# A change to a kernel

A Trainium2 kernel in Tile for eight cores. Each change is traced through the code before it is run; then its result is given, and at the end why.

## The inputs

From the reference program:

~~~python
D_MODEL = 1024
BATCH = 1
SEQ = 256
DEPTH = 1
HG_HEADS = 8
HG_DK = 128
HG_DV = 128
HG_WIDTH = HG_HEADS * HG_DK
HG_VWIDTH = HG_HEADS * HG_DV
HG_CHUNK = 64
NORM_EPS = 1e-5
RW_HEAD = 64
RW_HEADS = D_MODEL // RW_HEAD
RW_WIDTH = RW_HEADS * RW_HEAD
DECAY_LORA = 64
AAA_LORA = 64
MV_LORA = 32
GATE_LORA = 128
RW_LN_EPS = 64e-5
RW_SPLITS = (RW_WIDTH, RW_WIDTH, RW_WIDTH, DECAY_LORA, DECAY_LORA, AAA_LORA, GATE_LORA)
RW_COLS = 3 * RW_WIDTH + 2 * DECAY_LORA + AAA_LORA + GATE_LORA
IN_SPLITS = (HG_WIDTH, HG_WIDTH, HG_WIDTH, HG_VWIDTH, HG_VWIDTH, RW_COLS, D_MODEL, D_MODEL)
IN_COLS = 3 * HG_WIDTH + 2 * HG_VWIDTH + RW_COLS + 2 * D_MODEL
N_EXPERTS = 32
TOP_K = 4
D_EXPERT = D_MODEL
SWIGLU_ALPHA = 1.702
SWIGLU_LIMIT = 7.0
MOE_BLOCK = 256
DN_ALPHA = (2 * DEPTH) ** 0.25
DN_BETA = (8 * DEPTH) ** -0.25
kernel_name = 'hgrn2_rwkv7_gated_moe_deepnorm_encoder'
~~~

The reference program's inputs, by name, type and shape, before any split over the cores:

~~~text
x: bfloat16 [1, 256, 1024]
w_in: bfloat16 [1, 1024, 10560]
hg_lb_logits: bfloat16 [1, 1024]
hg_norm_w: bfloat16 [1, 128]
rw_mu: bfloat16 [1, 3392]
rw_w0: bfloat16 [1, 2, 1024]
rw_w_up: bfloat16 [1, 2, 64, 1024]
rw_a0: bfloat16 [1, 1024]
rw_a_up: bfloat16 [1, 64, 1024]
rw_g_up: bfloat16 [1, 128, 1024]
rw_k_k: bfloat16 [1, 1024]
rw_k_a: bfloat16 [1, 1024]
rw_r_k: bfloat16 [1, 16, 64]
rw_lnx_w: bfloat16 [1, 1024]
rw_lnx_b: bfloat16 [1, 1024]
rw_v_down: bfloat16 [0, 1024, 32]
rw_v_up: bfloat16 [0, 32, 1024]
rw_v0: bfloat16 [0, 1024]
proj_a: bfloat16 [1, 1024, 1024]
proj_b: bfloat16 [1, 1024, 1024]
w_out: bfloat16 [1, 1024, 1024]
ln1_g: bfloat16 [1, 1024]
ln1_b: bfloat16 [1, 1024]
router_w: bfloat16 [1, 1024, 32]
router_b: bfloat16 [1, 32]
moe_w1: bfloat16 [1, 32, 1024, 2048]
moe_b1: bfloat16 [1, 32, 2048]
moe_w2: bfloat16 [1, 32, 1024, 1024]
moe_b2: bfloat16 [1, 32, 1024]
ln2_g: bfloat16 [1, 1024]
ln2_b: bfloat16 [1, 1024]
~~~

## The kernel

This version passes the check below. Parts that the changes do not touch are left out, as marked.

~~~python
import numpy as np
import ml_dtypes
import concourse.bass as bass
from concourse import mybir
BF = mybir.dt.bfloat16
F32 = mybir.dt.float32
ALU = mybir.AluOpType
ACTF = mybir.ActivationFunctionType
AX = mybir.AxisListType
GROUPS = [list(range(8))]
ALPHA = 2.0 ** 0.25
CDEC = float(np.exp(-0.5))
CAP = 56
SW = 64
FILL = 0
OFFS = {
    1: 177344, 2: 54272, 3: 147456, 4: 196288, 5: 49152, 6: 195392, 7: 193472, 8: 195776, 9: 71712, 10: 73760,
    11: 75808, 12: 77856, 13: 79904, 14: 81952, 15: 84000, 16: 86048, 17: 88096, 18: 90144, 19: 152768, 20:
    156864, 21: 160960, 22: 165056, 23: 185024, 24: 0, 25: 16384, 26: 32768, 27: 108032, 28: 110080, 29:
    118784, 30: 118272, 31: 197440, 32: 112128, 33: 145408, 34: 169664, 35: 98304, 36: 180928, 37: 197568, 38:
    197600, 39: 198624, 41: 58368, 46: 62464, 47: 65568, 48: 102400, 49: 68640, 52: 169728, 53: 211936, 54:
    196544, 55: 196576, 56: 196608, 59: 129024, 61: 53248, 63: 199648, 64: 188224, 65: 49152, 66: 200672, 67:
    145920, 68: 201696, 69: 194880, 71: 202720, 72: 55296, 73: 49152, 74: 62464, 75: 53248, 76: 203744, 77:
    169792, 78: 193856, 79: 146432, 81: 194368, 82: 192960, 83: 114176, 84: 122880, 85: 123904, 89: 49152, 90:
    105472, 91: 130048, 92: 131072, 93: 146944, 94: 204768, 95: 205792, 96: 206816, 97: 132096, 98: 116224,
    99: 49152, 100: 65536, 101: 81920, 102: 133120, 103: 116224, 104: 120832, 111: 169152, 113: 134144, 114:
    135168, 115: 136192, 116: 124928, 120: 137216, 123: 122880, 124: 124928, 125: 126976, 129: 107520, 130:
    126976, 131: 128000, 132: 138240, 133: 139264, 134: 140288, 135: 141312, 136: 142336, 137: 143360, 138:
    133120, 139: 144384, 142: 105472, 145: 106496, 148: 128000, 149: 107520, 150: 126976, 153: 128000, 156:
    133120, 159: 105472, 160: 138240, 161: 106496, 164: 105472, 167: 126976, 170: 128000, 171: 107520, 172:
    106496, 175: 128000, 178: 133120, 181: 105472, 182: 139648, 183: 126976, 186: 138240, 189: 105472, 190:
    139264, 191: 133120, 192: 139520, 193: 133120, 194: 126976, 199: 137216, 202: 128000, 203: 140288, 204:
    105472, 207: 107520, 209: 134144, 210: 139264, 211: 139776, 212: 126976, 213: 138240, 214: 102400, 217:
    102400, 218: 103424, 222: 107520, 224: 102400, 225: 104448, 226: 122880, 229: 102400, 234: 204768, 235:
    205280, 237: 205792, 239: 207840, 240: 208864, 241: 206304, 242: 197184, 244: 196672, 245: 204256, 246:
    182976, 249: 209888, 250: 210912, 254: 197600, 255: 199648, 256: 206816, 257: 114688, 262: 98304, 263:
    187072, 264: 207328, 265: 211936, 266: 204512, 267: 200672, 268: 198624, 270: 204544, 271: 204576, 272:
    204608, 273: 204640, 274: 201696, 275: 203744, 277: 202720, 279: 169152, 280: 169408, 281: 169280, 282:
    188096, 283: 114688, 284: 131072, 285: 169152, 286: 173248, 287: 178368, 289: 152768, 290: 164544, 291:
    156864, 292: 157888, 293: 157920, 294: 160448, 295: 160960, 296: 152768, 297: 177344, 298: 185024, 299:
    164608, 300: 188864, 301: 189888, 302: 190912, 303: 191936, 308: 157888, 310: 156864, 311: 158656, 312:
    159552, 313: 192960, 314: 193856, 315: 0, 321: 156864, 322: 158656, 323: 159552, 324: 193984, 325: 194880,
    326: 16384, 327: 156864, 328: 192960, 329: 157888, 330: 158016, 331: 164672, 337: 156864, 339: 187072,
    340: 193984, 341: 194880, 342: 195776, 343: 50176, 344: 49152, 348: 32768, 349: 50176, 350: 51072, 351:
    51968, 352: 52864, 354: 53760, 355: 32768, 357: 49152, 358: 50944, 359: 51840, 360: 52736, 361: 202720,
    362: 203744, 366: 49152, 367: 201696, 368: 200672, 369: 198624, 370: 199520, 372: 204768, 374: 49152, 375:
    188096, 376: 188992, 377: 195008, 378: 193984, 381: 0, 382: 80896, 383: 79872, 384: 98304, 385: 99200,
    386: 205792, 388: 206816, 391: 49152, 392: 0, 393: 16384, 394: 32768, 395: 164736, 396: 57344, 397: 69632,
    398: 196032, 399: 61440, 400: 65536, 406: 71680, 407: 207840, 408: 208864, 409: 209888, 410: 210912, 412:
    71680, 413: 197600, 414: 199648, 415: 198624, 416: 200672, 418: 71680, 419: 201696, 420: 202720, 421:
    187072, 422: 193984, 424: 71680, 425: 195008, 426: 188096, 427: 73728, 428: 74752, 430: 71680, 431: 75776,
    432: 76800, 433: 77824, 434: 78848, 436: 71680, 437: 79872, 438: 80896, 439: 98304, 440: 99328, 442:
    71680, 443: 100352, 444: 101376, 445: 102400, 446: 103424, 448: 71680, 449: 104448, 450: 105472, 451:
    106496, 452: 107520, 459: 108544, 461: 109568, 464: 110592, 466: 111616, 472: 71680, 473: 112640, 474:
    113664, 475: 189120, 476: 81920, 478: 71680, 479: 82944, 480: 83968, 481: 84992, 482: 86016, 484: 71680,
    485: 87040, 486: 88064, 487: 89088, 488: 90112, 490: 71680, 491: 91136, 492: 92160, 493: 93184, 494:
    94208, 496: 71680, 497: 95232, 498: 96256, 499: 97280, 500: 114688, 502: 71680, 503: 115712, 504: 116736,
    505: 117760, 506: 118784, 508: 71680, 509: 119808, 510: 120832, 511: 121856, 512: 122880, 514: 71680, 515:
    123904, 516: 124928, 517: 125952, 518: 126976, 525: 128000, 527: 129024, 530: 130048, 532: 192960, 538:
    71680, 539: 180928, 540: 181952, 541: 203744, 542: 152768, 544: 71680, 545: 153792, 546: 154816, 547:
    155840, 548: 160960, 550: 71680, 551: 161984, 552: 163008, 553: 177344, 554: 178368, 556: 71680, 557:
    179392, 558: 190144, 559: 131072, 560: 132096, 562: 71680, 563: 133120, 564: 134144, 565: 135168, 566:
    136192, 568: 71680, 569: 137216, 570: 138240, 571: 139264, 572: 140288, 574: 71680, 575: 141312, 576:
    142336, 577: 143360, 578: 144384, 580: 71680, 581: 145408, 582: 146432, 583: 205792, 584: 185024, 591:
    186048, 593: 191168, 596: 206816, 598: 208864, 604: 71680, 605: 207840, 606: 209888, 607: 210912, 608:
    199648, 610: 71680, 611: 197600, 612: 198624, 613: 200672, 614: 202720, 616: 71680, 617: 201696, 618:
    187072, 619: 193984, 620: 188096, 622: 71680, 623: 195008, 624: 73728, 625: 74752, 626: 76800, 628: 71680,
    629: 75776, 630: 77824, 631: 78848, 632: 80896, 634: 71680, 635: 79872, 636: 98304, 637: 99328, 638:
    101376, 640: 71680, 641: 100352, 642: 102400, 643: 103424, 644: 105472, 646: 71680, 647: 104448, 648:
    106496, 649: 107520, 650: 108544, 657: 109568, 659: 110592, 662: 111616, 664: 113664, 666: 164032, 667:
    211936, 668: 164992, 669: 112640, 670: 189120, 672: 165024, 673: 196544, 674: 196576, 675: 196608, 676:
    81920}
REC = None
_S8 = ("core_a", "core_b", "hbm")
def input_shard_spec():
    return {
        "rw_w0": (None, None, _S8),
        "rw_w_up": (None, None, None, _S8),
        "rw_a0": (None, _S8),
        "rw_a_up": (None, None, _S8),
        "rw_g_up": (None, None, _S8),
        "rw_k_k": (None, _S8),
        "rw_k_a": (None, _S8),
        "rw_r_k": (None, _S8, None),
        "rw_lnx_w": (None, _S8),
        "rw_lnx_b": (None, _S8),
        "proj_a": (None, None, _S8),
        "proj_b": (None, None, _S8),
        "w_out": (None, _S8, None),
        "moe_w1": (None, _S8, None, None),
        "moe_b1": (None, _S8, None),
        "moe_w2": (None, _S8, None, None),
    }
def _consts():
    p = np.arange(128)
    cols = {}
    cols["ident"] = np.eye(128)
    same64 = (p[:, None] // 64 == p[None, :] // 64).astype(np.float64)
    cols["J"] = same64
    cols["J64"] = same64 / 64.0
    cols["C64"] = np.eye(128) - same64 / 64.0
    cols["ones128"] = np.full((128, 128), 1.0 / 128)
    j = (p % 64)[:, None]
    t = np.arange(64)[None, :]
    c2 = np.zeros((128, 2, 2, 64))
    c2[:, 0, 0] = j < t
    c2[:, 0, 1] = j <= t
    c2[:, 1, 0] = j > t
    c2[:, 1, 1] = j >= t
    cols["C2"] = c2.reshape(128, -1)
    tt, jj = (p % 64)[:, None], np.arange(64)[None, :]
    for h in (1, 2, 4, 8, 16, 32):
        same = tt // (2 * h) == jj // (2 * h)
        fw = same & (tt % (2 * h) >= h) & (jj % (2 * h) < h)
        bw = same & (tt % (2 * h) < h) & (jj % (2 * h) >= h)
        cols[f"L{h}"] = np.stack([fw, bw], 1).reshape(128, -1)
    cols["L1T"] = cols["L1"].reshape(128, 2, 64)[:, ::-1].reshape(128, -1)
    cols["I64"] = (tt == jj).astype(np.float64)
    s, t32 = (p % 32)[:, None], np.arange(32)[None, :]
    hm = np.zeros((128, 5, 2, 32))
    for i, h in enumerate((1, 2, 4, 8)):
        same = s // (2 * h) == t32 // (2 * h)
        hm[:, i, 0] = same & (s % (2 * h) < h) & (t32 % (2 * h) >= h)
        hm[:, i, 1] = same & (s % (2 * h) >= h) & (t32 % (2 * h) < h)
    h = 16
    hm[:, 4, 0] = (s < h) & (t32 >= h)
    hm[:, 4, 1] = (s >= h) & (t32 < h)
    cols["HM"] = hm.reshape(128, -1)
    cols["HD"] = (s == t32).astype(np.float64)
    g, tl = p // 32, p % 32
    sameg = g[:, None] == g[None, :]
    cols["Ltri"] = tl[:, None] < tl[None, :]
    cols["Ones4"] = np.ones((128, 128))
    cols["Rep"] = tl[:, None] == tl[None, :]
    sel = np.zeros((128, 2, 32))
    for hh in range(2):
        for a in range(16):
            sel[a::16, hh, hh * 16 + a] = 1.0
    cols["sel"] = sel.reshape(128, -1)
    off, parts, o = {}, [], 0
    for k, v in cols.items():
        v = np.asarray(v, np.float32)
        off[k] = (o, v.shape[1])
        o += v.shape[1]
        parts.append(v)
    return np.concatenate(parts, 1).astype(ml_dtypes.bfloat16), off
def kernel(tc, ins, outs, mkdbg=None):
    nc = tc.nc
    out = outs[0]
    cm = []
    def dbg(name, ap):
        if mkdbg is not None:
            d = mkdbg(name, list(ap.shape), ap.dtype)
            nc.gpsimd.dma_start(out=d[tuple(slice(None) for _ in ap.shape)], in_=ap)
    pid_sp = nc.sync.partition_id()
    pid_act = nc.scalar.partition_id()
    carr, coff = _consts()
    cdram = nc.inline_tensor(carr)
    NCOL = carr.shape[1]
    NC0 = sum(coff["ident"])
    NC1 = sum(coff["ones128"])
    c_sb = tc.sbuf_pool(name="all", bufs=1)
    SBP = c_sb.__enter__()
    c_ps = tc.psum_pool(name="psf", bufs=8)
    PS = c_ps.__enter__()
    uid = [0]
    def T(shape, dt):
        uid[0] += 1
        kw = {}
        if OFFS:
            kw["offset"] = OFFS[uid[0]]
        t_ = SBP.tile(list(shape), dt, name=f"t{uid[0]}", tag=f"u{uid[0]}", **kw)
        return t_ if REC is None else REC(uid[0], t_, int(np.prod(shape[1:])) * (2 if dt == BF else 4))
    def ps(shape=(128, 512), dt=F32):
        uid[0] += 1
        return PS.tile(list(shape), dt, name=f"p{uid[0]}", tag="ps")
    V, A, G, TE = nc.vector, nc.scalar, nc.gpsimd, nc.tensor
    def mm(o, lhsT, rhs, start=True, stop=True, **kw):
        return TE.matmul(o, lhsT=lhsT, rhs=rhs, start=start, stop=stop, skip_group_check=True, **kw)
    def after(i, *js):
        for j in js:
            tc.add_manual_dep(i.ins, j.ins.name, mybir.DependencyInfo(mybir.DependencyClass.NoSync, mybir.DependencyReason.DATA), reason="order")
    def after_sync(i, *js):
        for j in js:
            tc.add_manual_dep(i.ins, j.ins.name, mybir.DependencyInfo(mybir.DependencyClass.Sync, mybir.DependencyReason.DATA), reason="order")
    TANHS = []
    def tanh(*a, **k):
        i = A.activation(*a, ACTF.Tanh, **k)
        TANHS.append(i)
        return i
    LNS = []
    EXPS = []
    SCR = []
    def fill(n, *insts):
        for _ in range(n):
            f = mm(SCR[0][:, 0:512], z512[:, 0:128], z512[:])
            after(f, *insts)
    def rsqrt(dst, src, eps_ap):
        i = A.activation(dst, src, ACTF.Ln, bias=eps_ap)
        LNS.append(i)
        EXPS.append(A.activation(dst, dst, ACTF.Exp, scale=-0.5))
    def split_alpha(res):
        r = T([128, 256], F32)
        hl = T([128, 2, 256], BF)
        V.tensor_scalar(r[:], res, ALPHA, None, ALU.mult)
        V.tensor_copy(hl[:, 0], r[:])
        V.tensor_tensor(hl[:, 1], r[:], hl[:, 0], ALU.subtract)
        return hl
    def add_res(o, hl):
        mm(o, C("ident"), hl[:, 0], start=True, stop=False)
        mm(o, C("ident"), hl[:, 1], start=False, stop=False)
    w_in = ins["w_in"]
    wv = w_in[0].rearrange("(k p) n -> p k n", p=128)
    z512 = T([128, 512], BF)
    V.memset(z512[:], 0.0)
    xtok = T([128, 2, 1024], BF)
    xv = ins["x"][0].rearrange("(h p) d -> p h d", p=128)
    for h in range(2):
        nc.sync.dma_start(out=xtok[:, h, :], in_=xv[:, h, :])
    cb = T([128, NCOL], BF)
    nc.scalar.dma_start(out=cb[:, 0:NC0], in_=cdram[:, 0:NC0])
    def C(k):
        o, n = coff[k]
        return cb[:, o:o + n]
    rows = T([15, 128], BF)
    V.memset(rows[:], 0.0)
    mu = ins["rw_mu"]
    nc.scalar.dma_start(out=rows[0:3, :],
                        in_=mu[0, 0:3072].rearrange("(s n) -> s n", s=3)[:, bass.ds(pid_act * 128, 128)])
    nc.gpsimd.dma_start(out=rows[3:5, :], in_=mu[0, 3072:3328].rearrange("(a b) -> a b", a=2))
    nc.gpsimd.dma_start(out=rows[5:6, 0:64], in_=mu[0:1, 3328:3392])
    nc.gpsimd.dma_start(out=rows[6:8, :], in_=ins["rw_w0"][0])
# ... lines 233 to 271 left out
    def bulk_dma(**kw):
        d = nc.sync.dma_start(**kw)
        if len(bulk) >= 3:
            after_sync(d, bulk[-3])
        after_sync(d, *gates)
        bulk.append(d)
# ... lines 278 to 293 left out
    WS = weight_stream()
    def load(n, *gate):
        gates[:] = gate
        for _ in range(n):
            next(WS)
        gates.clear()
# ... lines 300 to 310 left out
    LN = ("ln1_g", "ln1_b", "ln2_g", "ln2_b")
# ... lines 312 to 344 left out
    def proj(o, wt, lo=0, n=128):
        for k in range(8):
            mm(o, wt[:, k, lo:lo + n], xT[:, k, :], start=(k == 0), stop=(k == 7))
    PB = T([128, 6, 258], BF)
# ... lines 349 to 351 left out
    SH = T([128, 6, 256], BF)
    SS = T([128, 6, 256], BF)
# ... lines 354 to 385 left out
    O = {}
    sgt = T([128, 2, 256], BF)
    def rwkv():
# ... lines 389 to 417 left out
        rn = T([128, 256], F32)
        V.tensor_scalar(rn[:], pk[:, 0:256], 1e-24, None, ALU.max)
        pl1 = A.preload_act_table_set("natural_log_exp_and_others")
        after(pl1, *TANHS)
# ... lines 422 to 428 left out
        IX = T([128, 2, 2, 256], F32)
        CS = T([128, 2, 256], F32)
# ... lines 431 to 433 left out
        G.tensor_copy(IX[:, 0, 0, :], CS[:, 0, :])
        V.tensor_tensor(IX[:, 1, :, :], CS[:], sg[:], ALU.subtract)
        V.tensor_tensor(IX[:, 0, 1, :].rearrange("p (c t) -> p c t", t=64),
                        cs4[:, 1, :, 63:64].to_broadcast([128, 4, 64]),
                        IX[:, 1, 1, :].rearrange("p (c t) -> p c t", t=64), ALU.subtract)
        V.tensor_tensor(IX[:, 1, 1, :].rearrange("p (c t) -> p c t", t=64),
                        cs4[:, 1, :, 63:64].to_broadcast([128, 4, 64]),
                        cs4[:, 1, :, :], ALU.subtract)
        EN = T([128, 2, 2, 256], BF)
        eni = A.activation(EN[:], IX[:], ACTF.Exp, scale=-CDEC)
        EP = T([128, 2, 256], BF)
# ... lines 445 to 458 left out
        def bd(ap):
            return ap.unsqueeze(1).to_broadcast([128, 2, 256])
        AR = T([128, 2, 4, 2, 64], BF)
# ... lines 462 to 465 left out
        BT = T([128, 2, 256], BF)
        V.tensor_tensor(BT[:], bd(bv[:]), EP[:], ALU.mult)
        KT = T([128, 2, 256], BF)
# ... lines 469 to 471 left out
        ABR = T([128, 2, 2, 2, 2, 64], BF)
        AKR = T([128, 2, 2, 2, 2, 64], BF)
# ... lines 474 to 490 left out
        def tok_tr(srcs, dst, eng):
            pt = ps([128, len(srcs), 128], BF)
            for i, s in enumerate(srcs):
                TE.transpose(pt[:, i, :], s, C("ident"))
            if eng is V:
                V.tensor_copy(dst, pt[:].rearrange("p a b -> p (a b)"))
            else:
                A.copy(dst, pt[:].rearrange("p a b -> p (a b)"))
# ... lines 499 to 509 left out
        PO = [slice(0, 64), slice(64, 128)]
# ... lines 511 to 527 left out
        def ev_copy(dst):
            def f(pp, h):
                if h == 0:
                    A.copy(dst[:, h], pp)
                else:
                    V.tensor_copy(dst[:, h], pp)
            return f
        def ev_act(dst):
            def f(pp, h):
                A.copy(dst[:, h], pp)
            return f
        QS = [128, 2, 2, 2, 64]
        X = T(QS, BF)
        rounds(lambda o, po, h, d, c2: mm(o, AKR[po, h, d, c2, 0, :], Vt[po, c2, 64 * h:64 * h + 64]), ev_copy(X))
        yield
        def lmask(hh):
            m = C(f"L{hh}" if not isinstance(hh, str) else hh).rearrange("p (d x) -> p d x", d=2)
            return m.unsqueeze(2).to_broadcast([128, 2, 2, 64])
        i64 = C("I64").unsqueeze(1).unsqueeze(1).to_broadcast([128, 2, 2, 64])
        AL = {}
# ... lines 548 to 558 left out
        for hh in (2, 4, 8, 16, 32):
            yield
            Y = T(QS, BF)
            rounds(lambda o, po, h, d, c2: mm(o, AL[hh][po, h, d, c2, :], Pm[po, h, d, c2, :]), ev_copy(Y))
            Pn = T(QS, BF)
            def ev_add(dst, old):
                def f(pp, h):
                    if h == 0:
                        V.tensor_tensor(dst[:, h], pp, old[:, h], ALU.add)
                    else:
                        A.copy(dst[:, h], pp)
                return f
            def acc(o, po, h, old_ap, lhsT, rhs):
                if h == 0:
                    return [mm(o, lhsT, rhs)]
                return [mm(o, C("I64")[po], old_ap, start=True, stop=False), mm(o, lhsT, rhs, start=False, stop=True)]
# ... lines 575 to 582 left out
        W_ = T(QS, BF)
        rounds(lambda o, po, h, d, c2: mm(o, Pm[po, h, d, c2, :], X[po, h, d, c2, :]), ev_copy(U0))
        rounds(lambda o, po, h, d, c2: mm(o, Pm[po, h, d, c2, :], At[po, d, c2, 64 * h:64 * h + 64]), ev_copy(W_))
        WT = T([128, 2, 4, 64], BF)
# ... lines 587 to 595 left out
        DT = T([128, 2, 4, 128], BF)
# ... lines 597 to 617 left out
        SB = T([128, 2, 4, 128], BF)
# ... lines 619 to 638 left out
        U = T(QS, BF)
# ... lines 640 to 678 left out
    def hgrn():
# ... lines 680 to 703 left out
        FA = T([128, 2, 256], F32)
        GA = T([128, 2, 256], F32)
# ... lines 706 to 718 left out
        def diag():
            MS = T([128, 10, 2, 32], F32)
# ... lines 721 to 725 left out
            MD = T([128, 2, 32], F32)
# ... lines 727 to 729 left out
            SD = T([128, 2, 32], BF)
# ... lines 731 to 734 left out
                       SD[:, hf, :], start=False, stop=True, tile_position=(0, 32 * i))
        totp = f_
        for li, h in enumerate((1, 2, 4, 8, 16, 32, 64, 128)):
            nb = 256 // (2 * h)
            yield
            if h == 32:
                diag()
                yield
            M = T([128, 2, 256], BF)
            sp = lambda ap: ap.rearrange("p d (b two h) -> p d b two h", two=2, h=h)
            V.tensor_tensor(sp(M[:])[:, :, :, 0, :], sp(FA[:])[:, :, :, 0, :], sp(KQ1[:])[:, :, :, 0, :], ALU.mult)
            V.tensor_tensor(sp(M[:])[:, :, :, 1, :], sp(GA[:])[:, :, :, 1, :], sp(KQ2[:])[:, :, :, 1, :], ALU.mult)
            if h < 32:
                pt, lj = (p32[0], li) if li < 2 else (p32[1], li - 2)
                for d in range(2):
                    for blk in range(8):
                        bs = slice(32 * blk, 32 * blk + 32)
                        q4 = 32 * (blk % 4)
                        mm(pt[q4:q4 + 32, lj, d, blk // 4, :], M[:, d, bs], M[:, d, bs], tile_position=(0, q4))
            else:
                for d in range(2):
                    for b in range(nb):
                        s0 = b * 2 * h if d == 0 else b * 2 * h + h
                        t0 = b * 2 * h + h if d == 0 else b * 2 * h
                        q4 = s0 % 128
                        mm(psc[q4:q4 + h, s0 // 128, t0:t0 + h], M[:, d, s0:s0 + h], M[:, d, t0:t0 + h],
                           start=False, stop=True, tile_position=(0, q4))
            if h < 128:
                tv = totp[:].rearrange("p d (b two) -> p d b two", two=2)
                G.tensor_tensor(sp(FA[:])[:, :, :, 0, :], sp(FA[:])[:, :, :, 0, :],
                                tv[:, :, :, 1:2].to_broadcast([128, 2, nb, h]), ALU.mult)
                G.tensor_tensor(sp(GA[:])[:, :, :, 1, :], sp(GA[:])[:, :, :, 1, :],
                                tv[:, :, :, 0:1].to_broadcast([128, 2, nb, h]), ALU.mult)
                tn = T([128, 2, nb], F32)
                G.tensor_tensor(tn[:], tv[:, :, :, 0], tv[:, :, :, 1], ALU.mult)
                totp = tn
        SC = T([128, 2, 256], BF)
        A.copy(SC[:, 0], psc[:, 0])
        V.tensor_copy(SC[:, 1], psc[:, 1])
        yield
        po = ps()
        for hf in range(2):
            mm(po[:, 0:256], vi[:, hf, :], SC[:, hf, :], start=(hf == 0), stop=(hf == 1))
        o2 = T([128, 256], BF)
        A.activation(o2[:], po[:, 0:256], ACTF.Square)
        pm = ps()
        mm(pm[:, 0:256], C("ones128"), o2[:])
        rr = T([128, 256], F32)
        rsqrt(rr[:], pm[:, 0:256], eps[:, 0:1])
        on = T([128, 256], F32)
        V.tensor_tensor(on[:], po[:, 0:256], ogw[:], ALU.mult)
        oaT = T([128, 256], BF)
        V.tensor_tensor(oaT[:], on[:], rr[:], ALU.mult)
        O["oaT"] = oaT
        dbg("oaT", oaT[:])
    R_, H_ = rwkv(), hgrn()
    next(R_)
    pz = ps()
    proj(pz[:, 0:256], wsl["zf"])
    proj(pz[:, 256:512], wsl["zb"])
    next(R_)
    pog = ps()
    proj(pog[:, 0:256], wsl["og"])
    pg = ps()
    proj(pg[:, 0:256], wsl["ga"])
    proj(pg[:, 256:512], wsl["gb"])
    pq = pog
    proj(pq[:, 256:512], wsl["q"])
    pi = ps([128, 2, 128])
    for h in range(2):
        for k in range(8):
            mm(pi[:, h, :], xT[:, k, h * 128:(h + 1) * 128], wsl["i"][:, k, :], start=(k == 0), stop=(k == 7))
    next(H_)
    load(9)
    for x_ in TANHS:
        after(x_, O["pl2"])
    pl = A.preload_act_table_set("natural_log_exp_and_others")
    after(pl, *TANHS)
    done_r = done_h = False
    n_ = 0
    while not (done_r and done_h):
        try:
            if not done_r:
                next(R_)
        except StopIteration:
            done_r = True
        n_ += 1
        try:
            if not done_h and (n_ > 1):
                next(H_)
        except StopIteration:
            done_h = True
    for x_ in LNS:
        after(x_, pl)
    LNS.clear()
    oaT, obT = O["oaT"], O["obT"]
    def gather(n, dst, src, pattern, how):
        inc = cc.remote_dma_broadcast_einops(dst, src, remote_sem=cc.sems[n], **{how: pattern})
        cc.wait_inc(cc.sems[n], inc, acquire=[dst])
    b1T = T([128, 4, 2, 2, 4], F32)
    pb1 = ps([128, 2, 2, 4, 4], BF)
    for nn in range(2):
        for par in range(2):
            for c in range(4):
                o_ = nn * 1024 + c * 256 + par
                TE.transpose(pb1[:, nn, par, c, :], b1s[:, o_:o_ + 255:2], C("ident")[0:4, 0:4])
    gm = T([128, 128], F32)
    V.tensor_scalar(gm[:], C("Rep"), 1.0 / 1024, None, ALU.mult)
    e4 = T([4, 128], BF)
    V.tensor_copy(e4[:].rearrange("p (g t) -> p g t", g=4), C("ident")[0:4, 0:4].unsqueeze(2).to_broadcast([4, 4, 32]))
    lnt = T([128, 4, 256], BF)
    for i in range(2):
        pln = ps([128, 2, 256])
        for j in range(2):
            mm(pln[:, j], e4[:], lnr[:, 2 * i + j, :])
        A.copy(lnt[:, 2 * i:2 * i + 2], pln[:])
    lnv = {nm: lnt[:, i, :] for i, nm in enumerate(LN)}
    A.copy(b1T[:], pb1[:].rearrange("p n q c e -> p e n q c"))
    xoh = split_alpha(xown[:])
    gather(1, oaA[:], oaT[:], "R p f -> S p R f", "repeat")
    gather(0, obA[:], obT[:], "R p f -> S p R f", "repeat")
    load(2, O["g1"])
    pma, pmb = ps(), ps()
    for k in range(8):
        mm(pma[:, 0:256], pja[:, k, :], oaA[:, k, :], start=(k == 0), stop=(k == 7))
    px = ps()
    add_res(px[:, 0:256], xoh)
    fill(3)
    ma = T([128, 256], F32)
    V.tensor_tensor(ma[:], pma[:, 0:256], sgt[:, 0, :], ALU.mult)
    for k in range(8):
        pmb_i = mm(pmb[:, 0:256], pjb[:, k, :], obA[:, k, :], start=(k == 0), stop=(k == 7))
    mb = T([128, 256], F32)
    V.tensor_tensor(mb[:], pmb[:, 0:256], sgt[:, 1, :], ALU.mult)
    mT = T([128, 2, 8, 16], BF)
    V.tensor_tensor(mT[:].rearrange("p h s a -> p s h a"), ma[:].rearrange("p (s h a) -> p s h a", s=8, h=2),
                    mb[:].rearrange("p (s h a) -> p s h a", s=8, h=2), ALU.add)
    po_ = T([128, 2, 1024], BF)
    sel = C("sel").rearrange("p (h m) -> p h m", h=2)
    def combine(pt, src, th):
        for g in range(4):
            mm(pt[32 * g:32 * g + 32, 0:256], sel[:, th, :], src[:, th * 1024 + g * 256:th * 1024 + (g + 1) * 256],
               start=False, stop=(th == 1), tile_position=(0, 32 * g))
    for th in range(2):
        for n in range(2):
            pw_ = ps()
            pwo = mm(pw_[:], mT[:, th].rearrange("p s a -> p (s a)"), w_out[:, n * 512:n * 512 + 512])
            g2_ = (A.copy if n else V.tensor_copy)(po_[:, th, n * 512:n * 512 + 512], pw_[:])
        gather(2 if th == 0 else 5, mR[:, th * 1024:(th + 1) * 1024], po_[:, th, :], "R (S a) f -> S (R a) f", "rearrange")
    load(3, g2_)
    fill(4, pwo)
    for th in range(2):
        combine(px, mR, th)
    LN_O = []
    def layernorm(x_, gname, bname, dsts):
        st, st2 = T([128, 1], F32), T([128, 1], F32)
        xj = T([128, 256], F32)
        V.tensor_scalar(xj[:], x_, 1.0, None, ALU.mult, ALU.add, accum_out=st[:])
        sq = T([128, 256], F32)
        A.activation(sq[:], x_, ACTF.Square, accum_out=st2[:])
        pst = ps([128, 2])
        mm(pst[:, 0:1], gm[:], st[:])
        mm(pst[:, 1:2], gm[:], st2[:])
        ms = T([128, 1], F32)
        V.tensor_copy(ms[:], pst[:, 0:1])
        m2 = T([128, 1], F32)
        V.tensor_tensor(m2[:], ms[:], ms[:], ALU.mult)
        var = T([128, 1], F32)
        var_i = V.tensor_scalar(var[:], pst[:, 1:2], m2[:, 0:1], 0.0, ALU.subtract, ALU.max)
        rstd = T([128, 1], F32)
        rsqrt(rstd[:], var[:], eps[:, 0:1])
        n_ = T([128, 256], F32)
        n_i = V.scalar_tensor_tensor(n_[:], xj[:], ms[:, 0:1], lnv[gname], ALU.subtract, ALU.mult)
        after(n_i, var_i)
        for d_ in dsts:
            LN_O.append(V.scalar_tensor_tensor(d_, n_[:], rstd[:, 0:1], lnv[bname], ALU.mult, ALU.add))
    x1 = T([128, 256], F32)
    xh = T([128, 256], BF)
    layernorm(px[:, 0:256], "ln1_g", "ln1_b", [xh[:], x1[:]])
    dbg("x1", x1[:])
    xl = T([128, 256], BF)
    V.tensor_tensor(xl[:], x1[:], xh[:], ALU.subtract)
    gather(3, x1A[:], xh[:], "R p f -> S p R f", "repeat")
    load(1, LN_O[0])
    ptr = ps([128, 2, 2, 128], BF)
    for i, s in enumerate((xh, xl)):
        for b in range(2):
            TE.transpose(ptr[:, i, b, :], s[:, b * 128:(b + 1) * 128], C("ident"))
    xr = T([128, 2, 2, 128], BF)
    A.copy(xr[:, 0], ptr[:, 0])
    V.tensor_copy(xr[:, 1], ptr[:, 1])
    plg = ps([32, 32])
    n = 0
    for i in range(2):
        for b in range(2):
            for g in range(4):
                plg_i = mm(plg[:], xr[:, i, b, 32 * g:32 * g + 32],
                           rtw[:, g * 2 + b, :], start=(n == 0), stop=(n == 15))
                n += 1
    fill(7, plg_i)
    lg = T([32, 32], F32)
    V.tensor_tensor(lg[:], plg[:], rtb[0:32, :], ALU.add)
    t8 = T([32, 8], F32)
    V.max(t8[:], lg[:])
    pen = T([32, 32], F32)
    V.tensor_scalar(pen[:], lg[:], t8[:, 3:4], -1e30, ALU.is_lt, ALU.mult)
    gts = T([32, 32], F32)
    g4_ = V.scalar_tensor_tensor(gts[:], lg[:], t8[:, 0:1], pen[:], ALU.subtract, ALU.add)
    gather(4, gA[:], gts[:], "R p f -> S p R f", "repeat")
    load(9, g4_)
    touch = [t_[:] for t_ in (oaA, obA, mR, x1A, gA)]
    cc1c.__exit__(None, None, None)
    rcv = T([128, 2048], BF)
    finA = T([128, 8, 256], BF)
    cc2c = tc.collective(replica_groups=GROUPS, shared_outs=[rcv[:], finA[:]], sems=4)
    cc = cc2c.__enter__()
    pl = A.preload_act_table_set("exp_and_others")
    after(pl, EXPS[-1])
    TANHS.clear()
    pid_v = nc.vector.partition_id()
    own = bass.ds(pid_v * 4, 4)
    mk = T([32, 8, 4], BF)
    V.tensor_scalar(mk[:], gA[:, :, own], -1e29, None, ALU.is_gt)
    ppos = ps([128, 3, 32])
    mk2 = mk[:].rearrange("p r e -> p (r e)")
    mm(ppos[:, 0, :], C("Ltri")[0:32], mk2, start=True, stop=False)
    for R in range(7):
        mm(ppos[:, 0, 4 * R + 4:32].rearrange("p (r e) -> p r e", e=4), C("Ones4")[0:32],
           mk[:, R, :].unsqueeze(1).to_broadcast([32, 7 - R, 4]), start=False, stop=(R == 6))
    mm(ppos[:, 2, :], C("Rep")[0:32], mk2)
    ppos_i = mm(ppos[:, 1, :], C("Ones4")[0:32], mk2)
    fill(2, ppos_i)
    rep_ = T([128, 8, 4], BF)
    A.copy(rep_[:], ppos[:, 2, :].rearrange("p (r e) -> p r e", e=4))
    pm1 = T([128, 8, 4], BF)
    pm1_i = V.scalar_tensor_tensor(pm1[:], ppos[:, 0, :].rearrange("p (r e) -> p r e", e=4), 1.0, rep_[:], ALU.add, ALU.mult)
    ge = T([32, 8, 32], F32)
    A.activation(ge[:], gA[:], ACTF.Exp)
    cnt = T([128, 4], F32)
    cnt_i = V.tensor_reduce(cnt[:], ppos[:, 1, :].rearrange("p (r e) -> p e r", e=4), AX.X, ALU.add)
    cmx = T([128, 1], F32)
    V.tensor_reduce(cmx[:], cnt[:], AX.X, ALU.max)
    cmi = T([128, 1], mybir.dt.int32)
    V.tensor_copy(cmi[:], cmx[:])
    c_ps.__exit__(None, None, None)
    c_po = tc.psum_pool(name="pso", bufs=1)
    PSO = c_po.__enter__()
    def pq_(shape, tag, dt=F32, bufs=1):
        uid[0] += 1
        return PSO.tile(list(shape), dt, name=f"o{uid[0]}", tag=tag, bufs=bufs)
    Pm_ = T([128, 4, 8, CAP], BF)
    Pg = T([32, 4, 8, SW], BF)
    G.memset(Pg[:, :, :, CAP:SW], 0.0)
    xeT = T([128, 4, 4, 2, CAP], BF)
    PgT = T([128, 4, 2, 8, 16], BF)
    gsb = T([32, 8, 4], BF)
    def onehot(dst, e, src, W=CAP):
        return V.tensor_tensor(dst, src[:, :, e].unsqueeze(2).to_broadcast([128, 8, W]),
                               io[:, 0:W].unsqueeze(1).to_broadcast([128, 8, W]), ALU.is_equal)
    def pick(rhs, n, dst):
        pgt = [pq_([128, 2, n], f"q{g}") for g in range(4)]
        for b in range(2):
            for R in range(8):
                for g in range(4):
                    gsl = slice(32 * g, 32 * g + 32)
                    mm(pgt[g][:, b], x1A[gsl, R, b * 128:(b + 1) * 128], rhs(gsl, R),
                       start=(R == 0), stop=(R == 7), tile_position=(32 * g, 0))
        return [(A.copy if g % 2 else V.tensor_copy)(dst(g), pgt[g][:]) for g in range(4)]
    def pgt_(pg, dst, onehot_, e):
        m_ = V.tensor_tensor(pg[:, :, 0:CAP], onehot_, gsb[:, :, e].unsqueeze(2).to_broadcast([32, 8, CAP]), ALU.mult)
        ppt = pq_([128, 2, 8, 16], "m", BF, 2)
        for hf in range(2):
            for R in range(8):
                TE.transpose(ppt[64 * hf:64 * hf + 64, :, R, :], pg[:, R, :], C("ident")[0:32, 0:32])
        A.copy(dst, ppt[:])
        return m_
    def w1(e, nn, xe, wt, ac, W=CAP):
        cg = max(1, 256 // W)
        for c0 in range(0, 4, cg):
            ph = pq_([128, 2, cg, W], f"h{(nn + c0) % 2}")
            for c in range(cg):
                for par in range(2):
                    o_ = (c0 + c) * 256 + par
                    for k in range(8):
                        mm(ph[:, par, c, :], wt[:, k, o_:o_ + 255:2], xe(k), start=(k == 0), stop=(k == 7))
            hb = T([128, 2, cg, W], F32)
            V.tensor_tensor(hb[:].rearrange("p q c w -> p (q c) w"), ph[:].rearrange("p q c w -> p (q c) w"),
                            b1T[:, e, nn, :, c0:c0 + cg].rearrange("p q c -> p (q c)").unsqueeze(2).to_broadcast([128, 2 * cg, W])
                            if cg == 4 else b1T[:, e, nn, :, c0].unsqueeze(2).to_broadcast([128, 2, W]), ALU.add)
            gl = T([128, cg, W], F32)
            V.tensor_scalar(gl[:], hb[:, 0], 7.0, None, ALU.min)
            ln_ = T([128, cg, W], F32)
            V.tensor_scalar(ln_[:], hb[:, 1], 7.0, -7.0, ALU.min, ALU.max)
            sx = T([128, cg, W], F32)
            tanh(sx[:], gl[:], scale=0.851)
            u_ = T([128, cg, W], F32)
            V.scalar_tensor_tensor(u_[:], ln_[:], 1.0, gl[:], ALU.add, ALU.mult)
            V.scalar_tensor_tensor(ac[:, nn * 4 + c0:nn * 4 + c0 + cg, 0:W], sx[:], 1.0, u_[:], ALU.add, ALU.mult)
    def w2(e, acT, wt, pgt, pout, start, stop, nh=1, done=None):
        w = 512 // nh
        ye = T([128, 512], BF)
        for i in range(nh):
            py = pq_([128, w], "m", F32, 2)
            for kk in range(8):
                for g2 in range(2):
                    mm(py[64 * g2:64 * g2 + 64, :], acT[:, kk, :], wt[:, kk, g2 * 512 + i * w:g2 * 512 + i * w + w],
                       start=(kk == 0), stop=(kk == 7), tile_position=(0, 64 * g2))
            A.activation(ye[:, i * w:i * w + w], py[:], ACTF.Copy, scale=0.5)
            yield
            for th in range(2):
                for g2 in range(2):
                    gsl = slice(64 * g2, 64 * g2 + 64)
                    mm(pout[th][g2][:, i * w:i * w + w], pgt[gsl, th].rearrange("p r a -> p (r a)"),
                       ye[gsl, i * w:i * w + w], start=start, stop=stop, tile_position=(64 * g2, 0))
            if done:
                done(i, w)
        yield
    ACS = [T([128, 8, SW], BF) for _ in range(4)]
    for a_ in ACS:
        G.memset(a_[:, :, CAP:SW], 0.0)
    def w1m(e, nn):
        w1(e, nn, lambda k: xeT[:, e, k // 2, k % 2, :], wpieces[(e, nn)], ACS[e])
    def new_pout():
        return [[pq_([128, 512], f"q{2 * a + b}") for b in range(2)] for a in range(2)]
    for r0 in (0, 4):
        i_ = V.tensor_tensor(Pm_[:, 0, r0:r0 + 4], pm1[:, r0:r0 + 4, 0].unsqueeze(2).to_broadcast([128, 4, CAP]),
                             io[:, 0:CAP].unsqueeze(1).to_broadcast([128, 4, CAP]), ALU.is_equal)
    after(cnt_i, i_)
    ev = pick(lambda gsl, R: Pm_[gsl, 0, R, :], CAP, lambda g: xeT[:, 0, g])
# ... lines 1064 to 1088 left out
    def to_part(i, w):
        for th in range(2):
            for g2 in range(2):
                o_ = g2 * 512 + i * w
                (A.copy if g2 else V.tensor_copy)(part[:, th, o_:o_ + w], pout[th][g2][:, i * w:i * w + w])
    def next_w2(e):
        g_ = w2(e, ACS[e], wpieces[(e, 2)], PgT[:, e], pout, e == 0, e == 3, 2 if e == 3 else 1, to_part if e == 3 else None)
        next(g_)
        return g_
    for e in range(4):
# ... lines 1099 to 1110 left out
        if e == 1:
# ... lines 1112 to 1117 left out
            V.tensor_copy(x1h[:, 0], pxb[:])
            V.tensor_tensor(x1h[:, 1], pxb[:], x1h[:, 0], ALU.subtract)
        if e >= 2:
            W2 = next_w2(e)
# ... lines 1122 to 1127 left out
    with tc.If(cmv > CAP):
        NP = -(-(256 - CAP) // SW)
# ... lines 1130 to 1176 left out
        after(pl, *TANHS)
        touch = [t_[:] for t_ in [pm1, io, x1A, gsb, b1T, pF, pmp, P3, G3, T3, x3, a3, part, cb, x1h, rcv, finA, lnt, gm] + fa]
    LNS.clear()
    c_po.__exit__(None, None, None)
    c_ps = tc.psum_pool(name="psl", bufs=2)
    PS = c_ps.__enter__()
# ... lines 1183 to 1200 left out
~~~

## The check

Each version is built for the chip and then run in the instruction-level simulator with its race detector on. The run must end, and the outputs must be finite and agree with the reference within bounds. A version can fail by a data race, a semaphore race, a deadlock, NaN or inf, wrong values, a read of memory that it has not written, or a refusal by the build. The simulator fills memory that was never written with NaN and refuses most reads of bytes that still belong to an earlier tile. Tile gives a tile its slot at its first write; tiles of one tag take their slots in the order in which the code first writes them, while other ready work may be reordered; a deadlock over slots is found when the kernel is built.

## Change 1, to the kernel above

~~~diff
--- before.py
+++ after.py
@@ -34,41 +34,41 @@
     102400, 218: 103424, 222: 107520, 224: 102400, 225: 104448, 226: 122880, 229: 102400, 234: 204768, 235:
     205280, 237: 205792, 239: 207840, 240: 208864, 241: 206304, 242: 197184, 244: 196672, 245: 204256, 246:
     182976, 249: 209888, 250: 210912, 254: 197600, 255: 199648, 256: 206816, 257: 114688, 262: 98304, 263:
-    187072, 264: 207328, 265: 211936, 266: 204512, 267: 200672, 268: 198624, 270: 204544, 271: 204576, 272:
-    204608, 273: 204640, 274: 201696, 275: 203744, 277: 202720, 279: 169152, 280: 169408, 281: 169280, 282:
-    188096, 283: 114688, 284: 131072, 285: 169152, 286: 173248, 287: 178368, 289: 152768, 290: 164544, 291:
-    156864, 292: 157888, 293: 157920, 294: 160448, 295: 160960, 296: 152768, 297: 177344, 298: 185024, 299:
-    164608, 300: 188864, 301: 189888, 302: 190912, 303: 191936, 308: 157888, 310: 156864, 311: 158656, 312:
-    159552, 313: 192960, 314: 193856, 315: 0, 321: 156864, 322: 158656, 323: 159552, 324: 193984, 325: 194880,
-    326: 16384, 327: 156864, 328: 192960, 329: 157888, 330: 158016, 331: 164672, 337: 156864, 339: 187072,
-    340: 193984, 341: 194880, 342: 195776, 343: 50176, 344: 49152, 348: 32768, 349: 50176, 350: 51072, 351:
-    51968, 352: 52864, 354: 53760, 355: 32768, 357: 49152, 358: 50944, 359: 51840, 360: 52736, 361: 202720,
-    362: 203744, 366: 49152, 367: 201696, 368: 200672, 369: 198624, 370: 199520, 372: 204768, 374: 49152, 375:
-    188096, 376: 188992, 377: 195008, 378: 193984, 381: 0, 382: 80896, 383: 79872, 384: 98304, 385: 99200,
-    386: 205792, 388: 206816, 391: 49152, 392: 0, 393: 16384, 394: 32768, 395: 164736, 396: 57344, 397: 69632,
-    398: 196032, 399: 61440, 400: 65536, 406: 71680, 407: 207840, 408: 208864, 409: 209888, 410: 210912, 412:
-    71680, 413: 197600, 414: 199648, 415: 198624, 416: 200672, 418: 71680, 419: 201696, 420: 202720, 421:
-    187072, 422: 193984, 424: 71680, 425: 195008, 426: 188096, 427: 73728, 428: 74752, 430: 71680, 431: 75776,
-    432: 76800, 433: 77824, 434: 78848, 436: 71680, 437: 79872, 438: 80896, 439: 98304, 440: 99328, 442:
-    71680, 443: 100352, 444: 101376, 445: 102400, 446: 103424, 448: 71680, 449: 104448, 450: 105472, 451:
-    106496, 452: 107520, 459: 108544, 461: 109568, 464: 110592, 466: 111616, 472: 71680, 473: 112640, 474:
-    113664, 475: 189120, 476: 81920, 478: 71680, 479: 82944, 480: 83968, 481: 84992, 482: 86016, 484: 71680,
-    485: 87040, 486: 88064, 487: 89088, 488: 90112, 490: 71680, 491: 91136, 492: 92160, 493: 93184, 494:
-    94208, 496: 71680, 497: 95232, 498: 96256, 499: 97280, 500: 114688, 502: 71680, 503: 115712, 504: 116736,
-    505: 117760, 506: 118784, 508: 71680, 509: 119808, 510: 120832, 511: 121856, 512: 122880, 514: 71680, 515:
-    123904, 516: 124928, 517: 125952, 518: 126976, 525: 128000, 527: 129024, 530: 130048, 532: 192960, 538:
-    71680, 539: 180928, 540: 181952, 541: 203744, 542: 152768, 544: 71680, 545: 153792, 546: 154816, 547:
-    155840, 548: 160960, 550: 71680, 551: 161984, 552: 163008, 553: 177344, 554: 178368, 556: 71680, 557:
-    179392, 558: 190144, 559: 131072, 560: 132096, 562: 71680, 563: 133120, 564: 134144, 565: 135168, 566:
-    136192, 568: 71680, 569: 137216, 570: 138240, 571: 139264, 572: 140288, 574: 71680, 575: 141312, 576:
-    142336, 577: 143360, 578: 144384, 580: 71680, 581: 145408, 582: 146432, 583: 205792, 584: 185024, 591:
-    186048, 593: 191168, 596: 206816, 598: 208864, 604: 71680, 605: 207840, 606: 209888, 607: 210912, 608:
-    199648, 610: 71680, 611: 197600, 612: 198624, 613: 200672, 614: 202720, 616: 71680, 617: 201696, 618:
-    187072, 619: 193984, 620: 188096, 622: 71680, 623: 195008, 624: 73728, 625: 74752, 626: 76800, 628: 71680,
-    629: 75776, 630: 77824, 631: 78848, 632: 80896, 634: 71680, 635: 79872, 636: 98304, 637: 99328, 638:
-    101376, 640: 71680, 641: 100352, 642: 102400, 643: 103424, 644: 105472, 646: 71680, 647: 104448, 648:
-    106496, 649: 107520, 650: 108544, 657: 109568, 659: 110592, 662: 111616, 664: 113664, 666: 164032, 667:
-    211936, 668: 164992, 669: 112640, 670: 189120, 672: 165024, 673: 196544, 674: 196576, 675: 196608, 676:
+    187072, 264: 207328, 265: 211936, 266: 204512, 267: 200672, 268: 198624, 271: 204544, 272: 204576, 273:
+    204608, 274: 204640, 275: 201696, 276: 203744, 278: 202720, 280: 169152, 281: 169408, 282: 169280, 283:
+    188096, 284: 114688, 285: 131072, 286: 169152, 287: 173248, 288: 178368, 290: 152768, 291: 164544, 292:
+    156864, 293: 157888, 294: 157920, 295: 160448, 296: 160960, 297: 152768, 298: 177344, 299: 185024, 300:
+    164608, 301: 188864, 302: 189888, 303: 190912, 304: 191936, 309: 157888, 311: 156864, 312: 158656, 313:
+    159552, 314: 192960, 315: 193856, 316: 0, 322: 156864, 323: 158656, 324: 159552, 325: 193984, 326: 194880,
+    327: 16384, 328: 156864, 329: 192960, 330: 157888, 331: 158016, 332: 164672, 338: 156864, 340: 187072,
+    341: 193984, 342: 194880, 343: 195776, 344: 50176, 345: 49152, 349: 32768, 350: 50176, 351: 51072, 352:
+    51968, 353: 52864, 355: 53760, 356: 32768, 358: 49152, 359: 50944, 360: 51840, 361: 52736, 362: 202720,
+    363: 203744, 367: 49152, 368: 201696, 369: 200672, 370: 198624, 371: 199520, 373: 204768, 375: 49152, 376:
+    188096, 377: 188992, 378: 195008, 379: 193984, 382: 0, 383: 80896, 384: 79872, 385: 98304, 386: 99200,
+    387: 205792, 389: 206816, 392: 49152, 393: 0, 394: 16384, 395: 32768, 396: 164736, 397: 57344, 398: 69632,
+    399: 196032, 400: 61440, 401: 65536, 407: 71680, 408: 207840, 409: 208864, 410: 209888, 411: 210912, 413:
+    71680, 414: 197600, 415: 199648, 416: 198624, 417: 200672, 419: 71680, 420: 201696, 421: 202720, 422:
+    187072, 423: 193984, 425: 71680, 426: 195008, 427: 188096, 428: 73728, 429: 74752, 431: 71680, 432: 75776,
+    433: 76800, 434: 77824, 435: 78848, 437: 71680, 438: 79872, 439: 80896, 440: 98304, 441: 99328, 443:
+    71680, 444: 100352, 445: 101376, 446: 102400, 447: 103424, 449: 71680, 450: 104448, 451: 105472, 452:
+    106496, 453: 107520, 460: 108544, 462: 109568, 465: 110592, 467: 111616, 473: 71680, 474: 112640, 475:
+    113664, 476: 189120, 477: 81920, 479: 71680, 480: 82944, 481: 83968, 482: 84992, 483: 86016, 485: 71680,
+    486: 87040, 487: 88064, 488: 89088, 489: 90112, 491: 71680, 492: 91136, 493: 92160, 494: 93184, 495:
+    94208, 497: 71680, 498: 95232, 499: 96256, 500: 97280, 501: 114688, 503: 71680, 504: 115712, 505: 116736,
+    506: 117760, 507: 118784, 509: 71680, 510: 119808, 511: 120832, 512: 121856, 513: 122880, 515: 71680, 516:
+    123904, 517: 124928, 518: 125952, 519: 126976, 526: 128000, 528: 129024, 531: 130048, 533: 192960, 539:
+    71680, 540: 180928, 541: 181952, 542: 203744, 543: 152768, 545: 71680, 546: 153792, 547: 154816, 548:
+    155840, 549: 160960, 551: 71680, 552: 161984, 553: 163008, 554: 177344, 555: 178368, 557: 71680, 558:
+    179392, 559: 190144, 560: 131072, 561: 132096, 563: 71680, 564: 133120, 565: 134144, 566: 135168, 567:
+    136192, 569: 71680, 570: 137216, 571: 138240, 572: 139264, 573: 140288, 575: 71680, 576: 141312, 577:
+    142336, 578: 143360, 579: 144384, 581: 71680, 582: 145408, 583: 146432, 584: 205792, 585: 185024, 592:
+    186048, 594: 191168, 597: 206816, 599: 208864, 605: 71680, 606: 207840, 607: 209888, 608: 210912, 609:
+    199648, 611: 71680, 612: 197600, 613: 198624, 614: 200672, 615: 202720, 617: 71680, 618: 201696, 619:
+    187072, 620: 193984, 621: 188096, 623: 71680, 624: 195008, 625: 73728, 626: 74752, 627: 76800, 629: 71680,
+    630: 75776, 631: 77824, 632: 78848, 633: 80896, 635: 71680, 636: 79872, 637: 98304, 638: 99328, 639:
+    101376, 641: 71680, 642: 100352, 643: 102400, 644: 103424, 645: 105472, 647: 71680, 648: 104448, 649:
+    106496, 650: 107520, 651: 108544, 658: 109568, 660: 110592, 663: 111616, 665: 113664, 667: 164032, 668:
+    211936, 669: 164992, 670: 112640, 671: 189120, 674: 165024, 675: 196544, 676: 196576, 677: 196608, 678:
     81920}
 REC = None
 _S8 = ("core_a", "core_b", "hbm")
@@ -892,15 +892,15 @@
         V.tensor_scalar(xj[:], x_, 1.0, None, ALU.mult, ALU.add, accum_out=st[:])
         sq = T([128, 256], F32)
         A.activation(sq[:], x_, ACTF.Square, accum_out=st2[:])
-        pst = ps([128, 2])
-        mm(pst[:, 0:1], gm[:], st[:])
-        mm(pst[:, 1:2], gm[:], st2[:])
+        pm_, pv_ = ps([128, 1]), ps([128, 1])
+        mm(pm_[:], gm[:], st[:])
+        mm(pv_[:], gm[:], st2[:])
         ms = T([128, 1], F32)
-        V.tensor_copy(ms[:], pst[:, 0:1])
+        V.tensor_copy(ms[:], pm_[:])
         m2 = T([128, 1], F32)
         V.tensor_tensor(m2[:], ms[:], ms[:], ALU.mult)
         var = T([128, 1], F32)
-        var_i = V.tensor_scalar(var[:], pst[:, 1:2], m2[:, 0:1], 0.0, ALU.subtract, ALU.max)
+        var_i = V.tensor_scalar(var[:], pv_[:], m2[:, 0:1], 0.0, ALU.subtract, ALU.max)
         rstd = T([128, 1], F32)
         rsqrt(rstd[:], var[:], eps[:, 0:1])
         n_ = T([128, 256], F32)
~~~

### Trace

1. The diff, hunk by hunk.
   - Hunk 1 rewrites the end of `OFFS`: keys from 270 on are renumbered, with the byte offsets in their old order. It touches SBUF addresses, looked up by `uid`.
   - Hunk 2, in `layernorm`: `pst = ps([128, 2])` becomes `pm_, pv_ = ps([128, 1]), ps([128, 1])`. The two statistics matmuls, the copy to `ms` and the `var` instruction are redirected. It touches pool tag "ps" (`psf`, 8 buffers, then `psl`, 2) and PSUM banks. No written semaphore changes.

2. Does the renumbering give each SBUF tile its old address? `T` and `ps` both increment `uid`, and only `T` reads `OFFS[uid[0]]`. In the first call the old sequence was `x1` 263, `xh` 264, `st` 265, `st2` 266, `xj` 267, `sq` 268, `pst` 269 (absent from the table, as a PSUM tile should be), `ms` 270, `m2` 271, `var` 272, `rstd` 273, `n_` 274. The new sequence has `pm_` 269, `pv_` 270, `ms` 271, `m2` 272, `var` 273, `rstd` 274, `n_` 275. The new table reads 271: 204544, 272: 204576, 273: 204608, 274: 204640, 275: 201696, the five old addresses. Key 270 is absent, and no `T` asks for it.

3. Does the shift of one hold afterwards? After the call: `xl` old 275: 203744, new 276: 203744. `ptr` is a PSUM tile (276, now 277). `xr` old 277: 202720, new 278: 202720. `plg` is 279, and `lg` is 280: 169152 against the old 279: 169152. Gaps further on move too: old 459, 461, 464, 466, 472 become 460, 462, 465, 467, 473 with offsets 108544, 109568, 110592, 111616, 71680. Old 591, 593, 596, 598, 604 become 592, 594, 597, 599, 605. `pq_` also counts `uid` and sees the same shift. No `KeyError` or shifted address appears in these places.

4. Does the second call need a shift of two? Old: `st` 667: 211936, `st2` 668: 164992, `xj` 669: 112640, `sq` 670: 189120, `pst` 671, `ms` 672: 165024, then 673 to 675, and `n_` 676: 81920. New: `st` 668, `st2` 669, `xj` 670, `sq` 671, then `pm_` 672 and `pv_` 673, `ms` 674: 165024, `m2` 675: 196544, `var` 676: 196576, `rstd` 677: 196608, `n_` 678: 81920. The table carries exactly these, and skips 672 and 673.

5. Are the new operands legal? `mm(pm_[:], gm[:], st[:])` has an fp32 `gm` of 128 by 128 and `st` of 128 by 1, and writes 128 by 1 in fp32, the same shape and dtype as the old column. `V.tensor_copy(ms[:], pm_[:])` reads one PSUM input. The `var` instruction reads `pv_[:]` from PSUM and `m2[:, 0:1]`, a pointer scalar in SBUF, so there is one PSUM tensor input. The names `pm_` and `pv_` are local to `layernorm`; the tile `Pm_` differs in case and is untouched.

6. Do the written bits and values stay right? Both matmuls take the default `start=True, stop=True`. Formerly the second start cleared the bits of the first column's bank and left its data, as the Trainium skill's PSUM page states. Now each write covers its own one-column tile and overwrites it. `ms` gets gm-transposed times `st`, and `var` subtracts `m2` from gm-transposed times `st2`, as before. Neither tile has a column that is read but unwritten.

7. Does the split open a bank conflict? The copy of `pm_` may now run on VectorE while TensorE writes `pv_`. PSUM tiles are padded to a full bank and two live tiles hold different slots, so these are different banks, which the PSUM page says run clean. The read of `pm_` depends on its matmul and the read of `pv_` on the other, both edges traced by Tile. If `pv_` reuses a freed slot, its first write waits for the release of the earlier tile.

8. Can the first call run out of slots? In `psf` there are 8 slots. `px` is held until `xj` and `sq` have read it; the scratch in `SCR[0]` stays live for the later fills (its allocation is not printed). `pw_` tiles leave through the copies to `po_`, and `pma`, `pmb` through `ma`, `mb`. With `px`, scratch, `pm_` and `pv_` four slots are in use at this point, and `ptr` and `plg` follow. Any wait here would be on readers earlier in the code.

9. Can the second call deadlock with `bufs=2`? The caller lies in left-out lines 1183 to 1200, so its other PSUM tiles are not visible. Suppose `x_` lies in slot 0. `pm_` takes slot 1. `pv_` then needs either slot 0, released after `xj` (VectorE) and the Square (ScalarE) read `x_`, or slot 1, released after the copy to `ms`. The `st2` operand of the `pv_` matmul already requires the Square. The later `n_` reads `xj`, not `x_`, so `layernorm` itself does not hold `x_` longer.

10. A tighter case: suppose one unseen tile holds a slot throughout. Then `x_`, `pm_` and `pv_` pass in turn through the other. `pm_` waits for the two readers of `x_`. The copy to `ms` needs only `pm_`, and frees it. `pv_` is written next, and `var` reads it with `m2`, which came from `ms`. No instruction needs both PSUM tiles at once, so the chain has no cycle; it only costs time.

11. Does the ordering edge `after(n_i, var_i)` form a cycle with the new waits? `var_i` needs `pv_` and `m2`; `pv_` needs `st2` and a slot; neither needs `n_`. On VectorE the order copy, `m2`, `var`, `n_` remains possible, so the edge is satisfiable.

12. Weighing. The table, shapes, values and banks all close. The riskiest new access is the first write of `pv_` in the two-slot pool of the tail, and `V.tensor_copy(ms[:], pm_[:])` closes it, since it frees a slot without depending on `pv_`. What remains is the unseen tail and the shifted table entries that were only sampled. The forecast is a pass.

Verdict before the run: it passes the check (chance of passing: 92 in 100).

### Result

The version passed the check.

## Why change 1 passed

A near version was refused by the build:

~~~text
ValueError: Not enough space for pool "all" with 768.71875 kb per partition, max_allocated=0 in MemoryType.SB. There was 207.8740234375 kb per partition left
Pool allocated at kernel.py:107
~~~

From that version to this one:

~~~diff
--- before.py
+++ after.py
@@ -14,5 +14,61 @@
 SW = 64
 FILL = 0
-OFFS = {}
+OFFS = {
+    1: 177344, 2: 54272, 3: 147456, 4: 196288, 5: 49152, 6: 195392, 7: 193472, 8: 195776, 9: 71712, 10: 73760,
+    11: 75808, 12: 77856, 13: 79904, 14: 81952, 15: 84000, 16: 86048, 17: 88096, 18: 90144, 19: 152768, 20:
+    156864, 21: 160960, 22: 165056, 23: 185024, 24: 0, 25: 16384, 26: 32768, 27: 108032, 28: 110080, 29:
+    118784, 30: 118272, 31: 197440, 32: 112128, 33: 145408, 34: 169664, 35: 98304, 36: 180928, 37: 197568, 38:
+    197600, 39: 198624, 41: 58368, 46: 62464, 47: 65568, 48: 102400, 49: 68640, 52: 169728, 53: 211936, 54:
+    196544, 55: 196576, 56: 196608, 59: 129024, 61: 53248, 63: 199648, 64: 188224, 65: 49152, 66: 200672, 67:
+    145920, 68: 201696, 69: 194880, 71: 202720, 72: 55296, 73: 49152, 74: 62464, 75: 53248, 76: 203744, 77:
+    169792, 78: 193856, 79: 146432, 81: 194368, 82: 192960, 83: 114176, 84: 122880, 85: 123904, 89: 49152, 90:
+    105472, 91: 130048, 92: 131072, 93: 146944, 94: 204768, 95: 205792, 96: 206816, 97: 132096, 98: 116224,
+    99: 49152, 100: 65536, 101: 81920, 102: 133120, 103: 116224, 104: 120832, 111: 169152, 113: 134144, 114:
+    135168, 115: 136192, 116: 124928, 120: 137216, 123: 122880, 124: 124928, 125: 126976, 129: 107520, 130:
+    126976, 131: 128000, 132: 138240, 133: 139264, 134: 140288, 135: 141312, 136: 142336, 137: 143360, 138:
+    133120, 139: 144384, 142: 105472, 145: 106496, 148: 128000, 149: 107520, 150: 126976, 153: 128000, 156:
+    133120, 159: 105472, 160: 138240, 161: 106496, 164: 105472, 167: 126976, 170: 128000, 171: 107520, 172:
+    106496, 175: 128000, 178: 133120, 181: 105472, 182: 139648, 183: 126976, 186: 138240, 189: 105472, 190:
+    139264, 191: 133120, 192: 139520, 193: 133120, 194: 126976, 199: 137216, 202: 128000, 203: 140288, 204:
+    105472, 207: 107520, 209: 134144, 210: 139264, 211: 139776, 212: 126976, 213: 138240, 214: 102400, 217:
+    102400, 218: 103424, 222: 107520, 224: 102400, 225: 104448, 226: 122880, 229: 102400, 234: 204768, 235:
+    205280, 237: 205792, 239: 207840, 240: 208864, 241: 206304, 242: 197184, 244: 196672, 245: 204256, 246:
+    182976, 249: 209888, 250: 210912, 254: 197600, 255: 199648, 256: 206816, 257: 114688, 262: 98304, 263:
+    187072, 264: 207328, 265: 211936, 266: 204512, 267: 200672, 268: 198624, 271: 204544, 272: 204576, 273:
+    204608, 274: 204640, 275: 201696, 276: 203744, 278: 202720, 280: 169152, 281: 169408, 282: 169280, 283:
+    188096, 284: 114688, 285: 131072, 286: 169152, 287: 173248, 288: 178368, 290: 152768, 291: 164544, 292:
+    156864, 293: 157888, 294: 157920, 295: 160448, 296: 160960, 297: 152768, 298: 177344, 299: 185024, 300:
+    164608, 301: 188864, 302: 189888, 303: 190912, 304: 191936, 309: 157888, 311: 156864, 312: 158656, 313:
+    159552, 314: 192960, 315: 193856, 316: 0, 322: 156864, 323: 158656, 324: 159552, 325: 193984, 326: 194880,
+    327: 16384, 328: 156864, 329: 192960, 330: 157888, 331: 158016, 332: 164672, 338: 156864, 340: 187072,
+    341: 193984, 342: 194880, 343: 195776, 344: 50176, 345: 49152, 349: 32768, 350: 50176, 351: 51072, 352:
+    51968, 353: 52864, 355: 53760, 356: 32768, 358: 49152, 359: 50944, 360: 51840, 361: 52736, 362: 202720,
+    363: 203744, 367: 49152, 368: 201696, 369: 200672, 370: 198624, 371: 199520, 373: 204768, 375: 49152, 376:
+    188096, 377: 188992, 378: 195008, 379: 193984, 382: 0, 383: 80896, 384: 79872, 385: 98304, 386: 99200,
+    387: 205792, 389: 206816, 392: 49152, 393: 0, 394: 16384, 395: 32768, 396: 164736, 397: 57344, 398: 69632,
+    399: 196032, 400: 61440, 401: 65536, 407: 71680, 408: 207840, 409: 208864, 410: 209888, 411: 210912, 413:
+    71680, 414: 197600, 415: 199648, 416: 198624, 417: 200672, 419: 71680, 420: 201696, 421: 202720, 422:
+    187072, 423: 193984, 425: 71680, 426: 195008, 427: 188096, 428: 73728, 429: 74752, 431: 71680, 432: 75776,
+    433: 76800, 434: 77824, 435: 78848, 437: 71680, 438: 79872, 439: 80896, 440: 98304, 441: 99328, 443:
+    71680, 444: 100352, 445: 101376, 446: 102400, 447: 103424, 449: 71680, 450: 104448, 451: 105472, 452:
+    106496, 453: 107520, 460: 108544, 462: 109568, 465: 110592, 467: 111616, 473: 71680, 474: 112640, 475:
+    113664, 476: 189120, 477: 81920, 479: 71680, 480: 82944, 481: 83968, 482: 84992, 483: 86016, 485: 71680,
+    486: 87040, 487: 88064, 488: 89088, 489: 90112, 491: 71680, 492: 91136, 493: 92160, 494: 93184, 495:
+    94208, 497: 71680, 498: 95232, 499: 96256, 500: 97280, 501: 114688, 503: 71680, 504: 115712, 505: 116736,
+    506: 117760, 507: 118784, 509: 71680, 510: 119808, 511: 120832, 512: 121856, 513: 122880, 515: 71680, 516:
+    123904, 517: 124928, 518: 125952, 519: 126976, 526: 128000, 528: 129024, 531: 130048, 533: 192960, 539:
+    71680, 540: 180928, 541: 181952, 542: 203744, 543: 152768, 545: 71680, 546: 153792, 547: 154816, 548:
+    155840, 549: 160960, 551: 71680, 552: 161984, 553: 163008, 554: 177344, 555: 178368, 557: 71680, 558:
+    179392, 559: 190144, 560: 131072, 561: 132096, 563: 71680, 564: 133120, 565: 134144, 566: 135168, 567:
+    136192, 569: 71680, 570: 137216, 571: 138240, 572: 139264, 573: 140288, 575: 71680, 576: 141312, 577:
+    142336, 578: 143360, 579: 144384, 581: 71680, 582: 145408, 583: 146432, 584: 205792, 585: 185024, 592:
+    186048, 594: 191168, 597: 206816, 599: 208864, 605: 71680, 606: 207840, 607: 209888, 608: 210912, 609:
+    199648, 611: 71680, 612: 197600, 613: 198624, 614: 200672, 615: 202720, 617: 71680, 618: 201696, 619:
+    187072, 620: 193984, 621: 188096, 623: 71680, 624: 195008, 625: 73728, 626: 74752, 627: 76800, 629: 71680,
+    630: 75776, 631: 77824, 632: 78848, 633: 80896, 635: 71680, 636: 79872, 637: 98304, 638: 99328, 639:
+    101376, 641: 71680, 642: 100352, 643: 102400, 644: 103424, 645: 105472, 647: 71680, 648: 104448, 649:
+    106496, 650: 107520, 651: 108544, 658: 109568, 660: 110592, 663: 111616, 665: 113664, 667: 164032, 668:
+    211936, 669: 164992, 670: 112640, 671: 189120, 674: 165024, 675: 196544, 676: 196576, 677: 196608, 678:
+    81920}
 REC = None
 _S8 = ("core_a", "core_b", "hbm")
~~~

The most breakable place is the coupling between the PSUM split and the SBUF address table. `T` and `ps` share one counter, `uid`, and `T` takes `kw["offset"] = OFFS[uid[0]]`. The extra `ps([128, 1])` moves every later id up by one, and by two after the second `layernorm` call. The renumbered `OFFS` keeps each tile at its old byte: `ms` goes from 270: 204544 to 271: 204544, `n_` from 274: 201696 to 275: 201696, the last `n_` from 676: 81920 to 678: 81920. PSUM ids such as 269 and 270 have no key and need none.

The near version had `OFFS = {}`. Then `if OFFS:` is false and no offset is passed, while every tile still has its own tag, `tag=f"u{uid[0]}"`, in a pool with `bufs=1`. No two tiles share bytes, so the build message reports 768.71875 kb per partition wanted against 207.8740234375 kb left. The filled table is what lets tiles with disjoint lifetimes overlap. That rule comes from the code and the message together.

The split itself is sound. Each statistic has its own PSUM tile, and `V.tensor_copy(ms[:], pm_[:])` needs only `pm_`, so it can free a slot without `pv_`. The simulator pass settles nothing about the chip.

The trace in hindsight. Steps 2 to 4 decided it, by matching ids to offsets across both shifts; the recounted entries agree (271 to 275, 276, 278, 280, 460 to 473, 592 to 605, 668 to 678). Step 12 called `pv_` in the two-slot pool the riskiest access; the near version fails at the table instead, though only because the table is empty; a misnumbered table, which steps 2 to 4 checked by samples, was not run. Step 8 rested on the unprinted allocation behind `SCR[0]`; steps 9 and 10 rested on supposed slot holders in the left-out tail; step 4 inferred the second call from the offsets. The result settles these doubts for the simulator: every key that was asked for exists, the unsampled entries that the run reached served (whether it entered the arm under `tc.If(cmv > CAP)` is not printed), and the tail built without a slot deadlock.

To carry over. When a change adds a tile in a kernel whose SBUF offsets are keyed by a counter shared with PSUM tiles, recount the ids after every call of the changed function and match each later key to its old offset. Check too that the table is not empty where tiles have separate tags and fit only by overlapping.
